# A change to a kernel

A Trainium2 kernel in Tile. Each change is traced through the code before it is run; then its result is given, and at the end why.

## The inputs

From the reference program:

~~~python
D_MODEL = 1024
BATCH = 1
SEQ = 1024
DEPTH = 1
N_MEM = 256
SB_HEADS = 8
SB_HEAD_DIM = 64
SB_WIDTH = SB_HEADS * SB_HEAD_DIM
ML_HEADS = 4
ML_HEAD_DIM = 128
ML_WIDTH = ML_HEADS * ML_HEAD_DIM
ML_CONV = 4
ML_CHUNK = 128
XA_HEADS = 4
XA_HEAD_DIM = 128
XA_WIDTH = XA_HEADS * XA_HEAD_DIM
N_BRANCH = 3
D_FF = 2816
FF_CONV = 3
Q_BLOCK = 128
EPS = 1e-6
IN_SIZES = (SB_WIDTH, SB_WIDTH, SB_WIDTH, ML_WIDTH, ML_WIDTH, ML_WIDTH, ML_WIDTH,
            ML_HEADS, ML_HEADS, XA_WIDTH, N_BRANCH * D_MODEL)
IN_TOTAL = sum(IN_SIZES)
kernel_name = 'stickbreak_mlstm_memxattn_convffn_hybrid'
_drawn_inputs = setup_inputs
def setup_inputs(seed: int = 0) -> dict:
    key = jax.random.key(seed)
    ks = jax.random.split(key, 24)
    def nrm(k, shape, scale):
        return jax.random.normal(k, shape, jnp.float32) * scale
    def gain(k, shape):
        return 1.0 + 0.02 * jax.random.normal(k, shape, jnp.float32)
    return {
        'x': nrm(ks[0], (BATCH, SEQ, D_MODEL), 1.0),
        'mem': nrm(ks[1], (BATCH, N_MEM, D_MODEL), 1.0),
        'g_mix': gain(ks[2], (DEPTH, D_MODEL)),
        'w_in': nrm(ks[3], (DEPTH, D_MODEL, IN_TOTAL), D_MODEL ** -0.5),
        'ml_conv_w': nrm(ks[4], (DEPTH, ML_CONV, 2 * ML_WIDTH), ML_CONV ** -0.5),
        'ml_conv_b': nrm(ks[5], (DEPTH, 2 * ML_WIDTH), 0.01),
        'ml_b_i': nrm(ks[6], (DEPTH, ML_HEADS), 0.1),
        'ml_b_f': jnp.linspace(3.0, 6.0, ML_HEADS, dtype=jnp.float32)[None, :] + nrm(ks[7], (DEPTH, ML_HEADS), 0.1),
        'ml_g_out': gain(ks[8], (DEPTH, ML_HEADS, ML_HEAD_DIM)),
        'g_mem': gain(ks[9], (DEPTH, D_MODEL)),
        'w_mem_kv': nrm(ks[10], (DEPTH, D_MODEL, 2 * XA_WIDTH), D_MODEL ** -0.5),
        'xa_g_q': gain(ks[11], (DEPTH, XA_HEAD_DIM)),
        'xa_g_k': gain(ks[12], (DEPTH, XA_HEAD_DIM)),
        'w_sb_out': nrm(ks[13], (DEPTH, SB_WIDTH, D_MODEL), SB_WIDTH ** -0.5),
        'w_ml_out': nrm(ks[14], (DEPTH, ML_WIDTH, D_MODEL), ML_WIDTH ** -0.5),
        'w_xa_out': nrm(ks[15], (DEPTH, XA_WIDTH, D_MODEL), XA_WIDTH ** -0.5),
        'w_o': nrm(ks[16], (DEPTH, D_MODEL, D_MODEL), D_MODEL ** -0.5),
        'g_ffn': gain(ks[17], (DEPTH, D_MODEL)),
        'w_up': nrm(ks[18], (DEPTH, D_MODEL, 2 * D_FF), D_MODEL ** -0.5),
        'ff_conv_w': nrm(ks[19], (DEPTH, FF_CONV, 2 * D_FF), FF_CONV ** -0.5),
        'ff_conv_b': nrm(ks[20], (DEPTH, 2 * D_FF), 0.01),
        'w_down': nrm(ks[21], (DEPTH, D_FF, D_MODEL), D_FF ** -0.5),
    }
def setup_inputs(seed=0):
    import zlib
    import numpy as np
    out = dict(_drawn_inputs(seed))
    spreads = {}
    factors = {'g_mix': 4.01,
     'ml_conv_b': 64.0,
     'ml_b_i': 200.0,
     'ml_g_out': 96.2,
     'g_mem': 8.0,
     'xa_g_q': 8.0,
     'xa_g_k': 8.0,
     'g_ffn': 13.711,
     'ff_conv_b': 27.327}
    for name, (base, spread) in spreads.items():
        noise = np.random.default_rng([zlib.crc32(name.encode()), seed]).standard_normal(out[name].shape)
        drawn = base * np.exp(spread * noise) if base else spread * noise
        out[name] = __import__('jax').numpy.asarray(drawn.astype(out[name].dtype))
    for name, factor in factors.items():
        out[name] = (out[name] * factor).astype(out[name].dtype)
    return out
~~~

## The kernel

This version passes the check below. Parts that the changes do not touch are left out, as marked.

~~~python
import itertools
import math
from contextlib import ExitStack
import concourse.bass as bass
import concourse.tile as tile
from concourse import mybir
from concourse.masks import make_identity
from concourse._compat import with_exitstack
F32 = mybir.dt.float32
F32R = mybir.dt.float32r
AF = mybir.ActivationFunctionType
ALU = mybir.AluOpType
AX = mybir.AxisListType
PSUM = bass.MemoryType.PSUM
DRAM = bass.MemoryType.DRAM
P = 128
D = 1024
S = 1024
HALF = 512
KT = D // P
NMEM = 256
SBH, SBD = 8, 64
MLH, MLD = 4, 128
XAH, XAD = 4, 128
DFF = 2816
NF = DFF // P
NCH = S // P
EPS = 1e-6
NEG = -1.0
C_GMIX, C_GMEM, C_GFFN, C_CW, C_CB, C_GOUT, C_GQ, C_GK, C_FW, C_FB, C_BI, C_BF, C_END = (
    0, 8, 16, 24, 56, 64, 68, 69, 70, 202, 246, 247, 248)
T_SBQ, T_SBK, T_MLQ, T_MLK, T_MLO, T_XAQ, T_GATE = 0, 4, 8, 12, 16, 20, 24
@with_exitstack
def tile_hybrid_layer(ctx: ExitStack, tc: tile.TileContext, xT, memT, vecs, w_t, w_n, w_kv, w_if,
                      w_br, w_o, w_up, w_dn, outT):
    nc = tc.nc
    const = ctx.enter_context(tc.tile_pool(name="const", bufs=1))
    sb = ctx.enter_context(tc.tile_pool(name="sb", bufs=1))
    mx = ExitStack()
    mlp = mx.enter_context(tc.tile_pool(name="mlp", bufs=1))
    ps = ctx.enter_context(tc.tile_pool(name="ps", bufs=2, space=PSUM))
    px1 = ExitStack()
    psx = [px1.enter_context(tc.tile_pool(name="psx1", bufs=1, space=PSUM))]
    dr = ctx.enter_context(tc.tile_pool(name="dr", bufs=1, space=DRAM))
    uid = [0]
    def nm(s):
        uid[0] += 1
        return f"{s}_{uid[0]}"
    BUFS = {"h": 16, "pg": 16, "U": 5, "y": 2, "sx": 1, "raw": 2, "whi": 2, "wlo": 2, "hf": 4, "me": 2,
            "mw": 4, "sm": 22, "px": 2}
    late = [None]
    def T(shape, tag, dt=F32, bufs=None):
        pool = {"mw": mlp, "mst": mlp, "px": late[0], "sx": late[0]}.get(tag, sb)
        return pool.tile(shape, dt, tag=tag, name=nm(tag), bufs=bufs or BUFS[tag])
    def page(tag="pg", dt=F32):
        return T([P, S], tag, dt)
    def half(dt=F32):
        return T([P, HALF], "hf", dt)
    def wide():
        return T([P, S], "U")
    def two(tag):
        return psx[0].tile([P, 2, HALF], F32, tag=tag, name=nm("ps_" + tag), bufs=1)
    spare = {}
    def small(n, p=P):
        return T([p, n], "sm")
    def bank(tag):
        if tag in ("pj", "pv"):
            return ps.tile([P, HALF], F32, tag=tag, name=nm("ps_" + tag), bufs=2)
        if px1 is not None:
            if not spare.get(tag):
                t = two(tag)
                spare[tag] = [t[:, 1], t[:, 0]]
            return spare[tag].pop()
        return psx[0].tile([P, HALF], F32, tag=tag, name=nm("ps_" + tag), bufs=2)
    def dtile(shape, name):
        return dr.tile(shape, F32, tag=name, name=name)
    def hs(h):
        return slice(h * HALF, (h + 1) * HALF)
    def ts(t):
        return slice(t * P, (t + 1) * P)
    raw_id = T([P, P], "hf")
    make_identity(nc, raw_id)
    ident_r = const.tile([P, P], F32R, tag="ident", name="ident")
    nc.vector.tensor_copy(ident_r, raw_id)
    ident = ident_r.bitcast(F32)
    ones = const.tile([P, P], F32, tag="ones", name="ones")
    nc.vector.memset(ones, 1.0)
    ones_r = const.tile([P, 2], F32R, tag="ones_r", name="ones_r")
    nc.vector.tensor_copy(ones_r, ones[:, :2])
    nhalf = const.tile([P, 8], F32, tag="nhalf", name="nhalf")
    nc.vector.memset(nhalf, -0.5)
    vec = const.tile([P, C_END], F32, tag="vec", name="vec")
    def col(i, n=1):
        return vec[:, i:i + n]
    SOON = 40
    def split(src, hi, lo, eng=None):
        nc.scalar.activation(hi, src, AF.Copy)
        (eng or nc.vector).tensor_sub(lo, src, hi.bitcast(F32))
    def wsplit(src, tag=None, eng=None, raw=None):
        if raw is None:
            raw = T([P, S], "raw")
            nc.sync.dma_start(raw, src)
        hi = T([P, S], tag or "whi", F32R)
        lo = T([P, S], tag or "wlo", F32R)
        split(raw, hi, lo, eng)
        return hi, lo
    def mm3(out, lh, ll, rh, rl, start, stop, more=False):
        nc.tensor.matmul(out, lh, rh, start=start, stop=False, skip_group_check=more)
        nc.tensor.matmul(out, lh, rl, start=False, stop=False, skip_group_check=more)
        nc.tensor.matmul(out, ll, rh, start=False, stop=stop, skip_group_check=more)
    def rstd_cols(ps_cols, n, width):
        c = small(8)[:, :n]
        nc.vector.tensor_scalar(c, ps_cols, 1.0 / width, EPS, op0=ALU.mult, op1=ALU.add)
        r = small(8)[:, :n]
        nc.gpsimd.tensor_tensor(r, c, nhalf[:, :n], op=ALU.pow)
        return r
    def rstd(acc, n):
        nt = n // P
        pc = bank("tr")
        for t in range(nt):
            nc.tensor.matmul(pc[:, t:t + 1], acc[:, ts(t)], ones[:, :1], start=True, stop=True)
        return rstd_cols(pc[:, :nt], nt, D)
    def rstd_rows(acc, n):
        return spread(rstd(acc, n), n // P)
    def spread(r, nt):
        n = nt * P
        dg = half()
        for t in range(nt):
            nc.vector.tensor_scalar(dg[:, ts(t)], ident, r[:, t:t + 1], None, op0=ALU.mult)
        pb = bank("tr")
        nc.tensor.matmul(pb[:, :n], ones, dg[:, :n], start=True, stop=True)
        return pb[:, :n]
# ... lines 133 to 137 left out
    def mem_load(j):
        t = T([P, S], "y")
        mraw.append(t)
        nc.sync.dma_start(t.rearrange("p (k m) -> p k m", k=4), memT[4 * j:4 * j + 4].rearrange("k p m -> p k m"))
        for i in range(4):
            c = slice(i * NMEM, (i + 1) * NMEM)
            nc.scalar.activation(mg[j][:, c], t[:, c], AF.Copy, scale=col(C_GMEM + 4 * j + i))
    mtags = itertools.cycle(("raw", "whi", "wlo"))
    def mem_w(which, b):
        t = T([P, S], next(mtags))
        nc.sync.dma_start(t, w_kv[which, b])
        return t
    gqk = const.tile([P, 1], F32, tag="gqk", name="gqk")
    nc.vector.tensor_mul(gqk, col(C_GQ), col(C_GK))
    xkv_d = dtile([XAH, P, 2, NMEM], "xkv_d")
    def mem_stats():
        for t in mraw:
            nc.scalar.activation(t, t, AF.Square)
        a = mraw[0]
        nc.vector.tensor_add(a, a, mraw[1])
        for n in (512, 256):
            nc.vector.tensor_add(a[:, :n], a[:, :n], a[:, n:2 * n])
        pc = bank("tr")
        for t in range(2):
            nc.tensor.matmul(pc[:, t:t + 1], a[:, ts(t)], ones[:, :1], start=True, stop=True)
        return rstd_cols(pc[:, :2], 2, D)
    def mem_mm(pm, w, b):
        for m in range(2):
            for kk in range(2):
                k = 2 * b + kk
                c = slice((k % 4) * NMEM + m * P, (k % 4) * NMEM + (m + 1) * P)
                nc.tensor.matmul(pm[m], mg[k // 4][:, c], w[:, hs(kk)], start=(k == 0), stop=(k == KT - 1))
# ... lines 170 to 183 left out
    def mem_keys_out(kns):
        for m, kn in enumerate(kns):
            pt = bank("tr")
            for h in range(XAH):
                nc.tensor.transpose(pt[:, ts(h)], kn[:, ts(h)], ident)
            kt = half()
            nc.vector.tensor_scalar(kt, pt, gqk, None, op0=ALU.mult)
            nc.sync.dma_start(xkv_d[:, :, 0, ts(m)].rearrange("h p m -> p h m"), kt.rearrange("p (h m) -> p h m", h=XAH))
    def mem_values(pm, rm):
        for m in range(2):
            v = half()
            nc.scalar.activation(v, pm[m], AF.Copy, scale=rm[:, m:m + 1])
            nc.sync.dma_start(xkv_d[:, :, 1, ts(m)].rearrange("h p v -> p h v"), v.rearrange("p (h v) -> p h v", h=XAH))
# ... lines 197 to 199 left out
    def x_page(h, i):
        t = page()
        nc.sync.dma_start(t.rearrange("p (k r) -> p k r", k=2),
                          xT[2 * i:2 * i + 2, :, hs(h)].rearrange("k p r -> p k r"))
        return t
    def x_stats(xp):
        acc = []
        for i in range(4):
            sq = wide()
            nc.scalar.activation(sq, xp[i], AF.Square)
            acc.append(sq)
            if i:
                nc.vector.tensor_add(acc[0], acc[0], sq)
        a = acc[0][:, hs(0)]
        nc.vector.tensor_add(a, a, acc[0][:, hs(1)])
        return a
    def x_norm(h, xp, rows):
        for j in range(4):
            t = wide()
            for k in (2 * j, 2 * j + 1):
                u = t[:, hs(k % 2)]
                nc.vector.scalar_tensor_tensor(u, xp[j][:, hs(k % 2)], col(C_GMIX + k), rows, op0=ALU.mult, op1=ALU.mult)
                split(u, hh[k][:, hs(h)], hl[k][:, hs(h)])
            nc.sync.dma_start(hn_d[h, j], t)
# ... lines 224 to 237 left out
    for g in range(2):
        src = wraw[:, :, 4 * g:4 * g + 4]
        hi = wif[:, :, 32 * g:32 * g + 4]
        nc.scalar.activation(hi, src, AF.Copy)
        nc.vector.tensor_sub(wif[:, :, 64 + 32 * g:68 + 32 * g], src, hi.bitcast(F32))
    mem_mm(pk, wk[0], 0)
    mem_mm(pk, wk[1], 1)
# ... lines 245 to 247 left out
    for b in range(4):
        wv.append(mem_w(1, b))
    r = rstd(x_stats(xp[1]), HALF)
    mem_mm(pv, wv[0], 0)
    x_norm(1, xp[1], spread(r, 4))
    for b in range(1, 4):
        mem_mm(pv, wv[b], b)
    def proj(src, rh, rl, consume, halves=(1, 0), tag="pj"):
        wh, wl = wsplit(src)
        for h in halves:
            p = bank(tag() if callable(tag) else tag)
            for k in range(KT):
                mm3(p, wh[:, ts(k)], wl[:, ts(k)], rh[k][:, hs(h)], rl[k][:, hs(h)], k == 0, k == KT - 1)
            consume(h, p)
    def proj_in(i, consume):
        proj(w_t[i], hh, hl, consume)
    def proj_chunks(src, consume, halves=(1, 0)):
        with tc.high_priority(offset=SOON):
            wh, wl = wsplit(src)
        for h in halves:
            p = bank("pj")
            for k in range(KT):
                mm3(p, wh[:, ts(k)], wl[:, ts(k)], hh[k][:, hs(h)], hl[k][:, hs(h)], k == 0, k == KT - 1)
                if k in (1, 3, 5):
                    yield
            consume(h, p)
            yield
    def nat_chunks(which, consume, order=range(NCH - 1, -1, -1), ws=(), pauses=(3,)):
        with tc.high_priority(offset=SOON):
            ws = list(ws) + [wsplit(w_n[which, b], None if b < 2 or ws else "pg") for b in range(len(ws), 4)]
        for t in order:
            p = bank("pj")
            for k in range(KT):
                wh, wl = ws[k // 2]
                mm3(p, hh[k][:, ts(t)], hl[k][:, ts(t)], wh[:, hs(k % 2)], wl[:, hs(k % 2)],
                    k == 0, k == KT - 1)
                if k in pauses:
                    yield
            consume(t, p)
            yield
    def sb_qk(p):
        qs = [page(dt=F32R) for _ in range(2)]
        ks = [page(dt=F32R) for _ in range(2)]
        kz = [page(dt=F32R) for _ in range(2)]
        A, B = slice(0, 64), slice(64, 128)
        nc.gpsimd.memset(kz[0][B].bitcast(F32), 0.0)
        nc.gpsimd.memset(kz[1][A].bitcast(F32), 0.0)
        def eq(h, b):
            c = hs(h)
            nc.scalar.activation(qs[0][A, c], b[A], AF.Copy)
            nc.scalar.activation(qs[1][B, c], b[B], AF.Copy)
            nc.vector.tensor_sub(qs[0][B, c], b[A], qs[0][A, c].bitcast(F32))
            nc.vector.tensor_sub(qs[1][A, c], b[B], qs[1][B, c].bitcast(F32))
        def ek(h, b):
            c = hs(h)
            nc.scalar.activation(ks[0][A, c], b[A], AF.Copy)
            nc.scalar.activation(ks[1][B, c], b[B], AF.Copy)
            nc.scalar.activation(ks[0][B, c], b[A], AF.Copy)
            nc.scalar.activation(ks[1][A, c], b[B], AF.Copy)
            nc.vector.tensor_sub(kz[0][A, c], b[A], ks[0][A, c].bitcast(F32))
            nc.vector.tensor_sub(kz[1][B, c], b[B], ks[1][B, c].bitcast(F32))
        return (qs, ks, kz), lambda *a: itertools.chain(proj_chunks(w_t[T_SBQ + p], eq, *a),
                                                        proj_chunks(w_t[T_SBK + p], ek, *a))
    y_d = [dtile([4, P, S], f"y{b}_d") for b in range(3)]
    def store_y(b, j, h, src_ps):
        t = T([P, HALF], "me")
        nc.scalar.activation(t, src_ps, AF.Copy)
        nc.sync.dma_start(y_d[b][j, :, hs(h)], t)
    PIECES = [(rb, o) for rb in range(NCH - 1, -1, -1) for o in range(0, NCH - rb, 4)]
    carry = [None]
    acc_pv = [None]
    def sb_weights(p, st, rb, o):
# ... lines 320 to 323 left out
        for a in range(2):
            nc.tensor.matmul(z[:, a, :w], qs[a][:, ts(rb)], ks[a][:, c], start=True, stop=False)
            nc.tensor.matmul(z[:, a, :w], qs[a][:, ts(rb)], kz[a][:, c], start=False, stop=True)
        f, g = T([P, 2, HALF + 1], "U"), T([P, 2, HALF], "U")
        nc.scalar.activation(f[:, :, 1:w + 1], z[:, :, :w], AF.Sigmoid, scale=-0.125)
        nc.scalar.activation(g[:, :, :w], z[:, :, :w], AF.Sigmoid, scale=0.125)
        if o == 0:
            nc.gpsimd.memset(f[:, :, 0:1], 1.0)
            for t, fill in ((f[:, :, 1:P + 1], 1.0), (g[:, :, :P], 0.0)):
                nc.gpsimd.affine_select(out=t, in_=t, pattern=[[0, 2], [1, P]], compare_op=ALU.is_gt, fill=fill,
                                        base=0, channel_multiplier=-1)
        else:
            nc.vector.tensor_copy(f[:, :, 0:1], carry[0])
        for a in range(2):
            nc.vector.tensor_tensor_scan(f[:, a, 1:w + 1], f[:, a, 1:w + 1], f[:, a, 1:w + 1],
                                         1.0 if o == 0 else f[:, a, 0:1], op0=ALU.mult, op1=ALU.bypass)
        nc.vector.tensor_mul(g[:, :, :w], g[:, :, :w], f[:, :, 0:w])
        carry[0] = f[:, :, w:w + 1]
        return g
    def sb_turn(rb, o, g):
        m = min(4, NCH - rb - o)
        w = m * P
        pt = two("tr")
        for a in range(2):
            for j in range(m):
                nc.tensor.transpose(pt[:, a, ts(j)], g[:, a, ts(j)], ident)
        wt = T([P, 2, HALF], "y")
        nc.scalar.activation(wt[:, :, :w], pt[:, :, :w], AF.Copy)
        return wt
# ... lines 353 to 368 left out
    def gates_if():
        for h in (1, 0):
# ... lines 371 to 373 left out
                nc.tensor.matmul(p[:100], wif[:, k, :100], hl[k][:, hs(h)], start=False, stop=(k == KT - 1))
            for g in range(2):
                a, b = half(), half()
                nc.scalar.activation(a[:MLH], p[64 + 32 * g:68 + 32 * g], AF.Copy)
                nc.vector.scalar_tensor_tensor(b[:MLH], p[32 * g:32 * g + 4], vec[:MLH, C_BI + g:C_BI + g + 1],
                                               a[:MLH], op0=ALU.add, op1=ALU.add)
                nc.sync.dma_start(if_d[g, :, hs(h)], b[:MLH])
            yield
    st, chunks = sb_qk(0)
    early = []
    for b in range(2):
        raw = T([P, S], "y")
        nc.sync.dma_start(raw, w_n[0, b])
        early.append(wsplit(None, "pg", raw=raw))
    xp[0] = [x_page(0, i) for i in range(4)]
    for _ in chunks((1,)):
        pass
    sbv = {}
    def ev_sbv(t, p):
        if t % 2:
            sbv[t // 2] = T([P, 2, HALF], "pg")
        nc.scalar.activation(sbv[t // 2][:, t % 2, :], p, AF.Copy)
    gif = gates_if()
    next(gif)
    vals = nat_chunks(0, ev_sbv, ws=early)
    for _ in range(2):
        next(vals)
    a = x_stats(xp[0])
    for _ in range(1):
        next(vals)
    r = rstd(a, HALF)
    for _ in range(2):
        next(vals)
    x_norm(0, xp[0], spread(r, 4))
    for _ in range(3):
        next(vals)
    kn = mem_keys(pk, rm)
    mem_values(pv, rm)
    for _ in range(4):
        next(vals)
    mem_keys_out(kn)
    for _ in vals:
        pass
    for _ in itertools.chain(gif, chunks((0,))):
        pass
    R = NCH * MLH
    def suffix(cur, op, ring):
        s = 1
        while s < P:
            nxt = next(ring)
            nc.vector.tensor_tensor(nxt[:, :P - s], cur[:, :P - s], cur[:, s:], op=op)
            nc.vector.tensor_copy(nxt[:, P - s:], cur[:, P - s:])
            cur = nxt
            s *= 2
        return cur
    me_d = dtile([2, R, P], "me_d")
    cols = const.tile([P, 3, R], F32, tag="cols", name="cols")
    def gate_rows():
        boxes = [T([P, MLH, P], "mw") for _ in range(2)]
        gi, gf, e, u, lu, bcur, r6, r7 = (boxes[i // 4][:R, i % 4] for i in range(8))
        for g, t in ((0, gi), (1, gf)):
            nc.sync.dma_start(t, if_d[g].rearrange("h (c t) -> c h t", t=P))
        nc.scalar.activation(e, gf, AF.Abs)
        nc.scalar.activation(e, e, AF.Exp, scale=-1.0)
        nc.vector.tensor_scalar(u, e, 1.0, None, op0=ALU.add)
        nc.scalar.activation(lu, u, AF.Ln)
        nc.vector.scalar_tensor_tensor(e, u, 1.0, e, op0=ALU.subtract, op1=ALU.subtract)
        nc.vector.reciprocal(u, u)
        nc.vector.tensor_mul(e, e, u)
        nc.vector.tensor_sub(lu, lu, e)
        nc.vector.scalar_tensor_tensor(bcur, gf, 0.0, lu, op0=ALU.min, op1=ALU.subtract)
        bcum = suffix(bcur, ALU.add, itertools.cycle((r6, r7)))
        ga = gi
        nc.vector.tensor_sub(ga, gi, bcum)
        amax = suffix(ga, ALU.max, itertools.cycle((e, u)))
        bl_d = dtile([2, R], "bl_d")
        nc.sync.dma_start(bl_d[0].rearrange("(r o) -> r o", o=1), bcum[:, 0:1])
        nc.sync.dma_start(bl_d[1].rearrange("(r o) -> r o", o=1), amax[:, 0:1])
        yield
        last = wide()[:MLH, :16]
        for g in range(2):
            nc.sync.dma_start(last[:, 8 * g:8 * g + 8].rearrange("h (c o) -> h c o", o=1),
                              bl_d[g].rearrange("(c h o) -> h c o", h=MLH, o=1))
        mp = small(8, MLH)
        nc.gpsimd.memset(mp, 0.0)
        for c in range(NCH - 1, 0, -1):
            nc.gpsimd.tensor_scalar(mp[:, c - 1:c], mp[:, c:c + 1], last[:, 8 + c:9 + c], last[:, c:c + 1],
                                    op0=ALU.max, op1=ALU.add)
        mp_d = dtile([NCH, MLH], "mp_d")
        nc.sync.dma_start(mp_d.rearrange("c (h o) -> h c o", o=1), mp.rearrange("h (c o) -> h c o", o=1))
        yield
        mprev = small(1, R)
        nc.sync.dma_start(mprev, mp_d.rearrange("c (h o) -> (c h) o", o=1))
        gm, ge, gw, gfl = gf, lu, bcur, u
        nc.gpsimd.tensor_scalar(gm, amax, mprev, -1.0, op0=ALU.max, op1=ALU.mult)
        nc.scalar.activation(ge, gm, AF.Exp, bias=mprev)
        nc.scalar.activation(gw, ga, AF.Exp, bias=gm[:, 0:1])
        nc.gpsimd.tensor_sub(gfl, gm, bcum)
        nc.scalar.activation(gfl, gfl, AF.Exp)
        nc.sync.dma_start(me_d[0], gm)
        nc.sync.dma_start(me_d[1], ge)
        yield
        pt = bank("tr")
        for i, t in enumerate((ga, gw, gfl)):
            nc.tensor.transpose(pt[:, i * R:(i + 1) * R], t, ident[:R, :R])
        nc.scalar.activation(cols.rearrange("p a r -> p (a r)"), pt[:, :3 * R], AF.Copy)
        yield
    rows_step = gate_rows()
    v_d = dtile([NCH, P, HALF], "v_d")
    def ev_v(t, p):
        v = half()
        nc.scalar.activation(v, p, AF.Copy)
        nc.sync.dma_start(v_d[t], v)
    weights, turned = [], []
    def turn_next():
        p, rb, o, g = weights.pop(0)
        turned.append((p, rb, o, sb_turn(rb, o, g)))
    def apply_two():
        for _ in range(2):
            sb_apply(*turned.pop(0))
    for p in range(4):
        now = st
        if p < 3:
            st, chunks = sb_qk(p + 1)
            chunks = chunks()
        else:
            chunks = nat_chunks(1, ev_v, [0, 1, 2, 3, 7, 6, 5, 4], pauses=(1, 3, 5))
        for n, (rb, o) in enumerate(PIECES):
            g = sb_weights(p, now, rb, o)
            if len(turned) == 2:
                apply_two()
            if len(weights) == 2:
                turn_next()
            weights.append((p, rb, o, g))
            for _ in range(1 if n % 2 == 0 or n in (1, 3) else 2):
                next(chunks, None)
            if (p, n) == (0, 2):
                next(rows_step)
        if p < 3:
            for _ in chunks:
                pass
    apply_two()
    turn_next()
    next(chunks)
    next(chunks)
    turn_next()
    next(chunks)
    next(chunks)
    apply_two()
    spare.clear()
    px1.close()
    px1 = None
    psx[0] = ctx.enter_context(tc.tile_pool(name="psx2", bufs=2, space=PSUM))
    gate_d = dtile([3 * KT, P, S], "gate_d")
    def gate_out(i, h, src, dst):
        nc.scalar.activation(dst, src, AF.Tanh, scale=0.5)
        nc.sync.dma_start(gate_d[i, :, hs(h)], dst)
    cyc = [0, 0, 0, 0]
    LONG, SHORT = ["pj", "tr"], ["pv", "z"]
    RAWS = [itertools.chain(("raw", "raw", "pg"), itertools.repeat("raw")), itertools.repeat("pg")]
    def turn(i, tags):
        cyc[i] += 1
        return tags[cyc[i] % len(tags)]
    def pair(tag):
        t = T([P, 2, HALF], tag, F32R)
        return t[:, 0], t[:, 1]
    def quarter(tag):
        return [pair(tag) for _ in range(4)]
    def qring(src, soon=SOON):
        t = pair(turn(0, ("whi", "wlo")))
        with tc.high_priority(offset=soon):
            split(src, *t)
        return t
    def prod(p, a, b, start=True):
        for k in range(4):
            mm3(p, a[0][:, ts(k)], a[1][:, ts(k)], *b[k], start and k == 0, k == 3, not start)
    def halves(src, tag):
        if tag == "me":
            t = [T([P, HALF], tag) for _ in range(2)]
            for i in range(2):
                nc.sync.dma_start(t[i], src[:, hs(i)])
            return t
        r = T([P, S], tag)
        nc.sync.dma_start(r, src)
        return r[:, hs(0)], r[:, hs(1)]
    def sums(eng, w, s1, s2):
        a1, b1, a2, b2 = w
        eng.tensor_add(s1, a2, b2)
        eng.tensor_sub(a2, a1, a2)
        eng.tensor_sub(s2, s1, a1)
    def seven(w1, w2, x, done, eng=None, ready=None):
        eng = eng or nc.vector
        w, s1, s2, hl1 = ready or ((*halves(w1, next(RAWS[0])), *halves(w2, next(RAWS[1]))), None, None, None)
        a1, b1, a2, b2 = w
        L, p2 = bank(turn(2, LONG)), bank(turn(3, SHORT))
        prod(L, hl1 or qring(a1), x["au"])
        c1 = wide()
        up, lo = c1[:, hs(1)], c1[:, hs(0)]
        nc.scalar.activation(up, L, AF.Copy)
        prod(p2, qring(b1), x["bu"])
        nc.vector.tensor_add(up, up, p2)
        if not ready:
            s1, s2 = half(), a1
            sums(eng, w, s1, s2)
        yield
        prod(L, qring(s2, 1000 if ready else SOON), x["t2"], False)
        c2 = wide()
        nc.scalar.activation(c2[:, hs(1)], L, AF.Copy)
        R = bank(turn(3, SHORT))
        prod(R, qring(a2, 1000 if ready else SOON), x["t3"])
        yield
        prod(L, qring(s1), x["t1"], False)
        nc.scalar.activation(c2[:, hs(0)], L, AF.Copy)
        nc.vector.tensor_add(c2[:, hs(0)], c2[:, hs(0)], R)
        eng.tensor_sub(b1, b1, s2)
        yield
        prod(L, qring(b1), x["bl"], False)
        nc.scalar.activation(lo, L, AF.Copy)
        done(0, c1)
        prod(R, qring(b2), x["t4"], False)
        nc.vector.tensor_add(c2[:, hs(1)], c2[:, hs(1)], R)
        done(1, c2)
        yield
    def middle(u):
        next(u)
        next(u)
    def staged(units, ahead=1):
        units = list(units)
        live = [u for u in units[:ahead]]
        for u in live:
            next(u)
            yield
        for u in units[:ahead]:
            middle(u)
            yield
        todo = units[ahead:]
        for i, u in enumerate(units):
            new = todo.pop(0) if todo and i >= ahead - 1 else None
            if new:
                next(new)
                yield
            next(u)
            yield
            if new:
                middle(new)
                yield
    def halves_of(k0, h):
        return [(hh[k][:, hs(h)], hl[k][:, hs(h)]) for k in range(k0, k0 + 4)]
    def doubles(*tags):
        d = [[T([P, S], tag, F32R) for _ in range(2)] for tag in (tags[0], tags[-1])]
        return d, [(d[k // 2][0][:, hs(k % 2)], d[k // 2][1][:, hs(k % 2)]) for k in range(4)]
    gx = {"au": halves_of(0, 1), "bu": halves_of(4, 1), "bl": halves_of(4, 0), "t3": halves_of(0, 0)}
    gd = {}
    for n in ("t2", "t1", "t4"):
        gd[n], gx[n] = doubles("pg")
    def gx_part(j):
        au, al, bl, bu = wide(), wide(), wide(), wide()
        for t, h, i in ((au, 1, j), (al, 0, j), (bl, 0, 2 + j), (bu, 1, 2 + j)):
# ... lines 632 to 641 left out
    def gate_unit(i):
        def done(j, c):
            nc.scalar.activation(c, c, AF.Tanh, scale=0.5)
            nc.sync.dma_start(gate_d[i + j], c)
        return seven(w_t[T_GATE + i], w_t[T_GATE + i + 1], gx, done)
    xq_d = dtile([XAH, P, S], "xq_d")
    ss_d = dtile([XAH, S], "ss_d")
    def xa_q(h0):
        def done(g, c):
            nc.sync.dma_start(xq_d[h0 + g], c)
            sq = T([P, S], "y")
            nc.scalar.activation(sq, c, AF.Square)
            pc = bank("tr")
            for h in (1, 0):
                nc.tensor.matmul(pc[64 * h:64 * h + 1], ones[:, :1], sq[:, hs(h)], start=True, stop=True)
            for h in (1, 0):
                nc.scalar.activation(sq[:1, hs(h)], pc[64 * h:64 * h + 1], AF.Copy)
            nc.sync.dma_start(ss_d[h0 + g:h0 + g + 1], sq[:1])
        return seven(w_t[T_XAQ + h0], w_t[T_XAQ + h0 + 1], gx, done)
    KAP = (0.5, 0.5 / math.sqrt(MLD))
    cw = const.tile([P, 44], F32, tag="cw", name="cw")
# ... lines 663 to 667 left out
    def conv(u, taps, bias, out):
        nc.scalar.activation(out, u, AF.Identity, bias=bias, scale=taps[0])
        for s in range(1, len(taps)):
            nc.vector.scalar_tensor_tensor(out[:, :S - s], u[:, s:], taps[s], out[:, :S - s],
                                           op0=ALU.mult, op1=ALU.add)
    qk_d = dtile([2 * MLH, P, S], "qk_d")
    o_d = dtile([MLH, P, S], "o_d")
    def ml_qk(i):
        def done(g, c):
            j = 4 * g + i
            y = T([P, S], "y")
            conv(c, [cw[:, 4 * j + 3 - s:4 * j + 4 - s] for s in range(4)], cw[:, 32 + j:33 + j], y)
            nc.scalar.activation(c, y, AF.Tanh, scale=0.5 / KAP[g])
            nc.vector.scalar_tensor_tensor(y, c, 1.0, y, op0=ALU.add, op1=ALU.mult)
            nc.sync.dma_start(qk_d[j], y)
        return seven(w_t[T_MLQ + i], w_t[T_MLK + i], gx, done)
    def ml_o(j):
        def done(g, c):
            nc.scalar.activation(c, c, AF.Tanh, scale=0.5)
            nc.vector.tensor_scalar(c, c, 1.0, cw[:, 40 + j + g:41 + j + g], op0=ALU.add, op1=ALU.mult)
            nc.sync.dma_start(o_d[j + g], c)
        return seven(w_t[T_MLO + j], w_t[T_MLO + j + 1], gx, done)
    def ml_load(c):
        qk = T([P, 2, MLH, P], "y")
        for i in range(2):
            nc.sync.dma_start(qk[:, i], qk_d[4 * i:4 * i + 4, :, ts(c)].rearrange("h p t -> p h t"))
        rows = []
        for i in range(2):
            rows.append(T([P, MLH, P], "me"))
            nc.sync.dma_start(rows[i].rearrange("p h t -> p (h t)"),
                              me_d[i, 4 * c:4 * c + 4].rearrange("h t -> (h t)").partition_broadcast(P))
        return qk[:, 0], qk[:, 1], *rows
    def ml_chunk(c, loaded, state, vx, hm, kw):
        q, k, mm, ee = loaded
        heads = range(MLH)
        r0 = 4 * c
        def spread_cols(x):
            return x.unsqueeze(2).to_broadcast([P, MLH, P])
        nc.gpsimd.affine_select(out=mm, in_=mm, pattern=[[0, MLH], [-1, P]], compare_op=ALU.is_ge,
                                fill=-1e30, base=0, channel_multiplier=1)
        for g in range(2):
# ... lines 709 to 713 left out
        dec = small(MLH)
        nc.gpsimd.tensor_copy(dec, ee[:, :, 0])
        nc.vector.tensor_mul(qt, q, ee)
        pz = bank("z").rearrange("p (h t) -> p h t", h=MLH)
# ... lines 718 to 726 left out
        rd = small(MLH)
        first = state[0] is None
        for g in range(2):
            pn = bank("tr")[:, :258].rearrange("p (h v) -> p h v", h=2)
            for i in range(2):
                h = 2 * g + i
                if not first:
                    nc.tensor.matmul(pn[:, i], qt[:, h], state[g][:, i], start=True, stop=False)
                nc.tensor.matmul(pn[:, i], dt_[:, h], vx[g][:, i], start=first, stop=True)
            if c > 0:
                pst = bank("z")[:, :258].rearrange("p (h v) -> p h v", h=2)
                for i in range(2):
                    nc.tensor.matmul(pst[:, i], kw[:, 2 * g + i], vx[g][:, i], start=True, stop=True)
                if first:
                    state[g] = T([P, 2, 129], "mst", bufs=2)
                    nc.vector.tensor_copy(state[g], pst)
                else:
                    for i in range(2):
                        nc.vector.scalar_tensor_tensor(state[g][:, i], state[g][:, i], dec[:, 2 * g + i:2 * g + i + 1],
                                                       pst[:, i], op0=ALU.mult, op1=ALU.add)
            d = rd[:, 2 * g:2 * g + 2]
            nc.vector.scalar_tensor_tensor(d, pn[:, :, 128], -1.0, cols[:, 2, r0 + 2 * g:r0 + 2 * g + 2],
                                           op0=ALU.mult, op1=ALU.max)
            nc.vector.tensor_tensor(d, d, pn[:, :, 128], op=ALU.max)
            nc.vector.reciprocal(d, d)
            for i in range(2):
# ... lines 753 to 755 left out
        ss = small(MLH)
        nc.vector.tensor_reduce(ss, qt, axis=AX.X, op=ALU.add)
        og = T([P, MLH, P], "mw")
        nc.sync.dma_start(og, o_d[:, :, ts(c)].rearrange("h p t -> p h t"))
# ... lines 760 to 763 left out
        py = bank("tr").rearrange("p (h t) -> p h t", h=MLH)
# ... lines 765 to 771 left out
    def go(n):
        for _ in range(n):
            next(dense, None)
    for j in range(2):
        gx_part(j)
        for _ in range(6):
            next(chunks)
    go(3)
    LONG[:], SHORT[:] = ["pj"], ["pv"]
# ... lines 781 to 786 left out
    state = [None, None]
    kept = page().rearrange("p (n h t) -> p n h t", n=2, h=MLH)
    vx = [T([P, 2, 129], "hf") for _ in range(2)]
    for t in vx:
        nc.gpsimd.memset(t[:, :, 128:129], 1.0)
    old = None
    loaded = ml_load(NCH - 1)
    for c in range(NCH - 1, -1, -1):
        new = ml_chunk(c, loaded, state, vx, kept[:, 0], kept[:, 1])
        next(new)
        if old:
# ... lines 798 to 808 left out
    def xa_attn(h):
# ... lines 810 to 818 left out
        for hf in (1, 0):
# ... lines 820 to 844 left out
            for m in range(2):
                pts = bank("tr")
                for t in range(4):
                    nc.tensor.transpose(pts[:, ts(t)],
                                        prs[t // 2][:, t % 2 * NMEM + m * P:t % 2 * NMEM + (m + 1) * P], ident)
                pTs.append((half(F32R), T([P, HALF], "mw", F32R)))
                split(pts, *pTs[m])
            pv = bank("z")
# ... lines 853 to 858 left out
        for _ in range(4):
# ... lines 860 to 862 left out
    for _ in dense:
        pass
    mx.close()
    late[0] = ctx.enter_context(tc.tile_pool(name="late", bufs=1))
    merged = [page() for _ in range(KT)]
    def get_gate(i):
        th = wide()
        nc.sync.dma_start(th, gate_d[i])
        return th
    ths = {i: get_gate(i) for i in range(2)}
    ys = None
    for i in range(3 * KT):
        b, n = i // KT, i % KT
        if n == 0:
            ys = [wsplit(y_d[b][j], "h" if b else "pg") for j in range(4)]
        if n % 2 == 0:
            wh, wl = wsplit(w_br[b, n // 2])
        th = ths.pop(i)
        for h in (1, 0):
# ... lines 882 to 886 left out
            if b == 0:
                nc.vector.scalar_tensor_tensor(dst, t, 1.0, p, op0=ALU.add, op1=ALU.mult)
            else:
                nc.vector.scalar_tensor_tensor(t, t, 1.0, p, op0=ALU.add, op1=ALU.mult)
                nc.vector.tensor_add(dst, dst, t)
        if i + 2 < 3 * KT:
            ths[i + 2] = get_gate(i + 2)
    m_hi = [page("pg", F32R) for _ in range(KT)]
    m_lo = [page("h", F32R) for _ in range(KT)]
    for h in (1, 0):
        for n in range(KT):
            split(merged[n][:, hs(h)], m_hi[n][:, hs(h)], m_lo[n][:, hs(h)])
    x1_d = dtile([KT, P, S], "x1_d")
    full = [page() for _ in range(4)]
    def h2_upper(rows, x1s, k):
        t = full[k // 2][:, hs(k % 2)]
        nc.vector.scalar_tensor_tensor(t, x1s[k], col(C_GFFN + k), rows, op0=ALU.mult, op1=ALU.mult)
        split(t, *(bau, bbu)[k // 4][k % 4])
    bau, bbu = quarter("pg"), quarter("h")
    diff = [page("h") for _ in range(2)]
    early = None
    for h in (1, 0):
        x1s = []
        acc = half()
        x1p = [wide() if h else T([P, S], ("y", "px")[i // 2]) for i in range(4)]
        def ev(d):
            def f(h, p):
                xr = half()
                nc.sync.dma_start(xr, xT[d, :, hs(h)])
                x1 = x1p[d // 2][:, hs(d % 2)]
                nc.vector.scalar_tensor_tensor(x1, p, 0.5, xr, op0=ALU.mult, op1=ALU.add)
                nc.sync.dma_start(x1_d[d, :, hs(h)], x1)
                x1s.append(x1)
                if d == 0:
                    nc.scalar.activation(acc, x1, AF.Square)
                else:
                    nc.scalar.activation(xr, x1, AF.Square)
                    nc.vector.tensor_add(acc, acc, xr)
                if h == 0 and 0 < d <= 4:
                    nc.scalar.activation(x1s[d - 1], x1s[d - 1], AF.Copy, scale=col(C_GFFN + d - 1))
                if h == 0 and d >= 4:
                    nc.vector.scalar_tensor_tensor(diff[(d - 4) // 2][:, hs(d % 2)], x1, col(C_GFFN + d), x1s[d - 4],
                                                   op0=ALU.mult, op1=ALU.subtract)
            return f
        for d in range(KT):
            if h == 0 and d == 3:
                w = (*halves(w_up[0], "me"), *halves(w_up[NF], "h"))
                early = w, T([P, HALF], "sx"), wide()[:, :HALF]
                sums(nc.gpsimd, *early)
            if h == 0 and d == 6:
                early += (pair("U"),)
                split(w[0], *early[3])
            proj(w_o[d], m_hi, m_lo, ev(d), halves=(h,))
            if h == 0 and d > 0:
                if d == 1:
                    rows = rstd_rows(kept[0], HALF)
                for k in range(KT * (d - 1) // 7, KT * d // 7):
                    h2_upper(rows, kept[1], k)
        kept = (acc, x1s)
    act_d = dtile([NF // 2, 2, P, S], "act_d")
    RAWS[:] = itertools.cycle(("raw", "raw", "px", "px", "me")), itertools.cycle(("h", "pg", "pg", "h"))
    LONG[:], SHORT[:] = ["pj", "tr"], ["pv", "z"]
    def ffn_up(f):
        ys = {}
        def done(g, c):
            i = g * NF + f
            ys[g] = y = T([P, S], "y")
            conv(c, [col(C_FW + 3 * i + 2 - s) for s in range(3)], col(C_FB + i), y)
            if g:
                nc.scalar.activation(y, y, AF.Silu)
                nc.vector.tensor_mul(ys[0], ys[0], y)
                if f // 2 == 5:
                    nc.sync.dma_start(act_d[5, f % 2], ys[0])
                else:
                    nc.sync.dma_start(act_d[f // 2, :, :, hs(f % 2)].rearrange("h p r -> p h r"),
                                      ys[0].rearrange("p (h r) -> p h r", h=2))
        return seven(w_up[f], w_up[NF + f], fx, done, nc.gpsimd if f < 3 else None, early if f == 0 else None)
    fd, fx = {}, {"au": bau, "bu": bbu}
    for n, tags in (("t2", ("h",)), ("t3", ("pg",)), ("t1", ("h",)), ("bl", ("pg",)), ("t4", ("h", "pg"))):
        fd[n], fx[n] = doubles(*tags)
    units = [ffn_up(f) for f in range(NF)]
    rows = rstd_rows(kept[0], HALF)
    first = units[:3]
    for u in first:
        next(u)
    with tc.high_priority(offset=300):
        for j in range(2):
            for i in range(2):
                nc.vector.tensor_mul(diff[j][:, hs(i)], diff[j][:, hs(i)], rows)
            nc.vector.tensor_add(full[j], full[j], diff[j])
            split(full[j], *fd["t2"][j])
        for j in range(2):
            split(diff[j], *fd["t3"][j])
    for u in first[:2]:
        next(u)
    for j in range(2):
        bl = x1p[2 + j]
        for i in range(2):
            nc.vector.scalar_tensor_tensor(bl[:, hs(i)], bl[:, hs(i)], col(C_GFFN + 4 + 2 * j + i), rows,
                                           op0=ALU.mult, op1=ALU.mult)
        nc.vector.tensor_sub(x1p[j], bl, full[j])
        split(x1p[j], *fd["t1"][j])
    for u in first[:2]:
        next(u)
    for j in range(2):
        split(x1p[2 + j], *fd["bl"][j])
        nc.gpsimd.tensor_sub(full[2 + j], full[2 + j], full[j])
        split(full[2 + j], *fd["t4"][j])
    next(first[0])
    middle(first[2])
    next(first[1])
    last = first[2]
    for u in units[3:]:
        next(u)
        next(last)
        middle(u)
        last = u
    next(last)
    NJ, AHEAD = 6, 60
    odd = {}
    def act_load(q, h, j, tag):
        if j < 5:
            t = page(tag)
            nc.sync.dma_start(t, act_d[6 * (1 - q) + j, h])
            return t
        if q not in odd:
            odd[q] = page("pg")
            nc.sync.dma_start(odd[q], act_d[5, 1 - q])
        return odd[q][:, hs(h)]
    wcount = itertools.count()
    def w_load(q, i, j, tag=None):
        tag = tag or ("raw", "px" if len(wc) == 0 else "y")[next(wcount) % 2]
        t = page() if tag == "pg" else T([P, S], tag)
        if j == 5:
            nc.sync.dma_start(t[:, :HALF], w_dn[i, 5][:, hs(1 - q)])
            return t[:, :HALF]
        nc.sync.dma_start(t, w_dn[i, 6 * (1 - q) + j])
        return t
    def splits(src, tags):
        t = [half(F32R) if src.shape[1] == HALF else T([P, S], tag, F32R) for tag in tags]
        split(src, *t)
        return t
    def product(banks, weight, act, start, beside=None, ring=("pg", "h")):
        for j in range(NJ):
            with tc.high_priority(offset=AHEAD):
                wt = splits(weight(j), ("whi", "wlo"))
                ac = splits(act(j), ring)
            if beside:
                beside(j)
            for kk in range(2 if j < 5 else 1):
                for d in range(4):
                    c = slice(kk * HALF + d * P, kk * HALF + (d + 1) * P)
                    mm3(banks[d], wt[0][:, c], wt[1][:, c], ac[0][:, hs(kk)], ac[1][:, hs(kk)],
                        start and j == 0 and kk == 0, j == 5, not start)
    def x1_load(i, h):
        out = []
        for j in range(2):
            t = wide()
            d = 4 * i + 2 * j
            nc.sync.dma_start(t.rearrange("p (k r) -> p k r", k=2), x1_d[d:d + 2, :, hs(h)].rearrange("k p r -> p k r"))
            out += [t[:, hs(0)], t[:, hs(1)]]
        return out
    def grow(o, banks):
        with tc.high_priority(offset=SOON):
            for d in range(4):
                nc.vector.tensor_add(o[d], o[d], banks[d])
    def store(o, i, h):
        for d in range(4):
            nc.sync.dma_start(outT[4 * i + d, :, hs(h)], o[d])
    R = [bank(turn(2, LONG)) for _ in range(4)]
    L = [bank(turn(3, SHORT)) for _ in range(4)]
    au, al, bu, bl, wc = [], [], [], [], []
    def kept_as(lst, t):
        lst.append(t)
        return t
    def lower(j):
        al.append(act_load(0, 0, j, "h"))
        bl.append(act_load(1, 0, j, "h"))
    def beside2(j):
        if j % 2:
            lower(j // 2)
            if j > 1:
                t3(j // 2 - 1)
    def beside1(j):
        if j % 2 == 0:
            lower(3 + j // 2)
            t3(2 + j // 2)
        else:
            t2(j // 2)
        if j == 5:
            t3(5)
    def beside7(j):
        if j % 2 == 0:
            t2(3 + j // 2)
    def t3(j):
        nc.vector.tensor_sub(al[j], bl[j], al[j])
    def t2(j):
        nc.vector.tensor_add(au[j], au[j], al[j])
    def t1(j):
        nc.vector.tensor_sub(al[j], bl[j], au[j])
    def t4(j):
        nc.vector.tensor_sub(bu[j], bu[j], au[j])
        return bu[j]
    def s3(j):
        nc.vector.tensor_sub(wc[j], wc[j], w_load(0, 1, j))
        return wc[j]
    def s2(j):
        nc.vector.tensor_sub(wc[j], w_load(1, 1, j), wc[j])
        return wc[j]
    def s1(j):
        t = w_load(0, 0, j)
        nc.vector.tensor_add(t, t, wc[j])
        return t
    def s4(j):
        t = w_load(1, 0, j)
        nc.vector.tensor_sub(t, t, wc[j])
        return t
    product(R, lambda j: w_load(1, 0, j), lambda j: kept_as(bu, act_load(1, 1, j, "h" if j < 4 else "pg")), True, beside2)
    o1u = x1_load(0, 1)
    grow(o1u, R)
# ... lines 1107 to 1111 left out
    grow(o2l, R)
    product(L, s2, lambda j: au[j], False)
    o2u = x1_load(1, 1)
    grow(o2u, L)
    product(R, lambda j: w_load(1, 1, j), t4, False, t1)
    grow(o2u, R)
    store(o2u, 1, 1)
    product(L, s1, lambda j: al[j], False)
    grow(o2l, L)
    store(o2l, 1, 0)
# ... lines 1122 to 1126 left out
def _lay_out(inp):
    import numpy as np
    f = {k: np.asarray(v) for k, v in inp.items()}
    def tiles(w):
        n = w.shape[1] // P
        return w.reshape(KT, P, n, P).transpose(2, 1, 0, 3).reshape(n, P, KT * P)
    def wide(w):
        return w.reshape(4, 2, P, HALF).transpose(0, 2, 1, 3).reshape(4, P, 2 * HALF)
    def cols(v):
        return v.reshape(-1, P).T
# ... lines 1137 to 1152 left out
    a["w_o"] = tiles(f["w_o"][0])
    a["w_up"] = tiles(f["w_up"][0])
    a["w_dn"] = f["w_down"][0].reshape(NF // 2, 2, P, 2, HALF).transpose(3, 0, 2, 1, 4).reshape(2, NF // 2, P, S)
    z = np.zeros((P, C_END), np.float32)
    z[:, C_GMIX:C_GMIX + 8] = cols(f["g_mix"][0])
# ... lines 1158 to 1170 left out
_ARGS = ("xT", "memT", "vecs", "w_t", "w_n", "w_kv", "w_if", "w_br", "w_o", "w_up", "w_dn")
def kernel(**inputs):
# ... lines 1173 to 1178 left out
    for name in _ARGS:
        v = laid[name]
        arrays[f"in_{name}_dram"] = v
        args.append(nc.dram_tensor(f"in_{name}_dram", v.shape, mybir.dt.from_np(v.dtype), kind="ExternalInput").ap())
    args.append(nc.dram_tensor("out_0_dram", (KT, P, S), F32, kind="ExternalOutput").ap())
# ... lines 1184 to 1189 left out
~~~

## The check

Each version is built for the chip and then run in the instruction-level simulator with its race detector on. The run must end, and the outputs must be finite and agree with the reference within bounds. A version can fail by a data race, a semaphore race, a deadlock, NaN or inf, wrong values, a read of memory that it has not written, or a refusal by the build. The simulator fills memory that was never written with NaN and refuses most reads of bytes that still belong to an earlier tile. Tile gives a tile its slot at its first write; tiles of one tag take their slots in the order in which the code first writes them, while other ready work may be reordered; a deadlock over slots is found when the kernel is built.

## Change 1, to the kernel above

~~~diff
--- before.py
+++ after.py
@@ -965,10 +965,12 @@
     for n, tags in (("t2", ("h",)), ("t3", ("pg",)), ("t1", ("h",)), ("bl", ("pg",)), ("t4", ("h", "pg"))):
         fd[n], fx[n] = doubles(*tags)
     units = [ffn_up(f) for f in range(NF)]
-    rows = rstd_rows(kept[0], HALF)
     first = units[:3]
-    for u in first:
-        next(u)
+    next(first[0])
+    next(first[1])
+    r = rstd(kept[0], HALF)
+    next(first[2])
+    rows = spread(r, 4)
     with tc.high_priority(offset=300):
         for j in range(2):
             for i in range(2):
~~~

### Trace

1. The diff has one hunk.
 - `rows = rstd_rows(kept[0], HALF)` is removed before the first units; it was `rstd` then `spread`, with two `bank("tr")` tiles.
 - The loop over `first` becomes `next(first[0])`, `next(first[1])`, then `r = rstd(kept[0], HALF)`, then `next(first[2])`, then `rows = spread(r, 4)`.
 - Touched: PSUM tag "tr" (psx2, `bufs=2`), "sm" for `c` and `r`, "hf" for `dg` and for the `s1` of units 1 and 2. No shape, index or DMA changes.

2. Names and contents. `spread(r, 4)` has n = 512, so `rows` is `pb[:, :512]`, the same view as `rstd_rows` returned. `kept[0]` is `acc`, complete after the h = 0 pass. The first step of `seven` uses only `x["au"]` and `x["bu"]`, that is `bau` and `bbu`, already split by `h2_upper`. It does not need `rows`. Data definitions close.

3. SBUF rings. "sm" has 22 slots, and `r` is read by the four `tensor_scalar` calls building `dg`. "hf" has 4 slots. Unit 0 uses `early`, so it takes no `half()`. Units 1 and 2 each take one `s1`, held until their third step, and `dg` is the next "hf" tile. With `acc` that makes at most four: `acc`, `s1`, `s1`, `dg`. The older `xr` tiles can drain. This ring does not by itself block `dg`.

4. PSUM tags: which tag does each `L` take? `turn` increments `cyc[2]` and returns `tags[cyc[2] % 2]` with `LONG` = ["pj", "tr"]. Before the FFN, `seven` serves the XAQ tiles (4, two units), MLQ/MLK (8, four units), MLO (4, two units) and the gates (24, twelve units): 20 units if every gate pair goes through `gate_unit`. The counter rises once per unit even while `LONG` is ["pj"]. The lines that list the dense units and the merge loop's bank choice are left out; 20 is what the printed definitions give. A merge loop drawing one tag per half would add 48, which is even.

5. So units 0, 1, 2 see counters 21, 22, 23: "tr", "pj", "tr". `p2` comes from "pv" or "z" and is read early by `nc.vector.tensor_add(up, up, p2)`.

6. Old order of first writes on "tr": `pc`, `pb`, L0, L2. `pc` frees after `rstd_cols`, giving its slot to L0. L2 must wait for `pb`, whose last readers are the `diff` products and the `bl` `scalar_tensor_tensor` lines. Those need `rows`, `diff` and `x1p`, none of them a result of unit 2. The wait ends.

7. New order on "tr": L0, `pc`, L2, `pb`. L0 takes slot A and `pc` slot B. `rstd_cols` reads `pc` and frees B; L2 takes B. `pb` is the fourth tile and needs A or B.

8. When does A free? L0 is accumulated through `x["t2"]`, `x["t1"]` and `x["bl"]`, and last read by `nc.scalar.activation(lo, L, AF.Copy)`. Its second step is `prod(L, qring(s2, ...), x["t2"], False)`. That reads `fd["t2"]`, first filled by `split(full[j], *fd["t2"][j])`, after `nc.vector.tensor_mul(diff[j][:, hs(i)], diff[j][:, hs(i)], rows)`. That multiply reads `pb`.

9. When does B free? L2 also needs `x["t2"]` in its second step before its last read, so B waits on the same `rows`.

10. Can reordering break this? Could `pb` be written before L2? Tiles of one tag are first written in code order, and `next(first[2])` precedes `spread`. `tc.high_priority(offset=300)` moves priority, not dependencies. The cycle is: `pb` needs a slot, the slot needs L0 or L2 finished, both need `fd["t2"]`, and that needs `pb`.

11. The other parity: counters giving "pj", "tr", "pj" would leave only L1 on "tr". `pb` would then follow `pc` into its slot and the wait would end. That needs an odd number of earlier draws, which the even tile counts do not suggest.

12. Bank sharing: two live tiles never share a bank, and Tile orders reads against writes, so no race or collision precedes the stall. The added operands keep their engines: `pow` on gpsimd reads SBUF `c`, not PSUM.

13. Weighing: with "tr", "pj", "tr" the slot cycle holds on every schedule and would be found while slots are assigned at build. No other fault was found. The reservation is the unprinted unit list that fixes the parity. The forecast is a deadlock over the two "tr" slots.

Verdict before the run: it deadlocks (chance of passing: 16 in 100).

### Result

The version deadlocked.

~~~text
DeadlockException: Deadlock detected!
Tile me_1506_9367 (needed by I-9369, InstDMACopy from kernel.py::554) is waiting for a slot of tag 'me' of pool 'sb' (bufs=2); all of that tag's slots are held by me_1373_8442, me_1505_9366.
Tile raw_1523_9505 (needed by I-9506, InstDMACopy from kernel.py::557) is waiting for a slot of tag 'raw' of pool 'sb' (bufs=2); all of that tag's slots are held by raw_1427_8717, raw_1438_8769.
Tile px_1471_9092 (needed by I-9093, InstDMACopy from kernel.py::557) is waiting for a slot of tag 'px' of pool 'late' (bufs=2); all of that tag's slots are held by px_1350_8305, px_1351_8306.
Tile whi_1456_8909 (needed by I-8910, InstActivation from kernel.py::97) is waiting for a slot of tag 'whi' of pool 'sb' (bufs=2); all of that tag's slots are held by whi_1448_8833, whi_1452_8866.
Tile ps_tr_1447_8817 (needed by I-8818, InstMatmult from kernel.py::131) is waiting for a slot of tag 'tr' of pool 'psx2' (bufs=2); all of that tag's slots are held by ps_tr_1423_8685, ps_tr_1440_8773.
Tile wlo_1457_8927 (needed by I-8928, InstActivation from kernel.py::97) is waiting for a slot of tag 'wlo' of pool 'sb' (bufs=2); all of that tag's slots are held by wlo_1451_8851, wlo_1455_8884.
If the tiles on a line above must be live at the same time, raise bufs= for their tag or give some of them another tag.
  line 1186, in kernel: with tile.TileContext(nc) as tc:
~~~

## Trying a fix

Step 10 found the cycle. The waiting `ps_tr_1447`, first written by the `kernel.py::131` matmul, is `pb`; `ps_tr_1423` and `ps_tr_1440` are L0 and L2. `rows` needs a bank outside "tr"; tag "z" lets it stay after `next(first[2])`, as the change wants.

~~~diff
--- before.py
+++ after.py
@@ -123,10 +123,10 @@
     def rstd_rows(acc, n):
         return spread(rstd(acc, n), n // P)
-    def spread(r, nt):
+    def spread(r, nt, tag="tr"):
         n = nt * P
         dg = half()
         for t in range(nt):
             nc.vector.tensor_scalar(dg[:, ts(t)], ident, r[:, t:t + 1], None, op0=ALU.mult)
-        pb = bank("tr")
+        pb = bank(tag)
         nc.tensor.matmul(pb[:, :n], ones, dg[:, :n], start=True, stop=True)
         return pb[:, :n]
@@ -971,5 +971,5 @@
     r = rstd(kept[0], HALF)
     next(first[2])
-    rows = spread(r, 4)
+    rows = spread(r, 4, "z")
     with tc.high_priority(offset=300):
         for j in range(2):
~~~

Earlier "z" tiles here are `p2` banks, read without `rows`, so `pb` gets a slot. The following R0 and R1 alternate between "pv" and "z", so at most one joins `pb` in its two slots before the `diff` and `bl` reads finish. "tr" then carries only L0, `pc`, L2. PSUM stays at eight banks. The remaining risk is another ring cycle, perhaps "hf" with `dg` after both `s1`; four slots cover that count. Chance of passing: 88 in 100.

The patched version passed the check.

The run confirms that moving `pb` to "z" cures the fault for the check, with no second fault behind it; it was not run on a chip. The change's order stays whole, and one "z" slot is given up while `rows` is read. "`rows` needs a bank outside "tr"" is too strong: by the slot count, `spread` before `next(first[2])` would also end the wait, untried. "Carries only L0, `pc`, L2" holds for this stretch; later units use "tr" too.

## Why change 1 failed

The deciding rule comes from the section on the check: a tag's slots go out in the order in which its tiles are first written, and a cycle over slots stops the build. Before the change, `rstd_rows` stood ahead of the first units. Both of its banks were therefore written before any `L` that is held until `fd["t2"]` is filled, and the wait for `rows` could always end.

On a chip. The build stops while the instructions are being ordered, so no program exists and nothing reaches a chip.

The trace in hindsight. The forecast was right. Step 10 decided it, joining steps 7 to 9, and these steps hold.

Step 4 rested on left-out lines, the dense unit list and the merge loop. The result settles this doubt: two "tr" holders with a third tile waiting fit the parity of step 5, while the other parity, in step 11, would have let `pb` follow `pc`. The patched version passed with `pb` on "z", so neither the "hf" ring of step 3 nor any other ring hid a second fault.

To carry over. When a tile's first write, in PSUM or in SBUF, moves past code that holds tiles of the same tag, list that tag's first writes in the new order. Then ask whether any holder needs, through later work, the very tile that is queued behind it. Where the tag comes from a rotation, compute it with its counter.
